# A change to a kernel

A Trainium2 kernel in raw Bass. Each change is traced through the code before it is run; then its result is given, and at the end why.

## The inputs

From the reference program:

~~~python
D_MODEL = 1024
BATCH = 1
SEQ = 256
DEPTH = 2
MLA_HEADS = 16
MLA_Q_RANK = 384
MLA_KV_RANK = 256
MLA_NOPE = 64
MLA_ROPE = 32
MLA_QK = MLA_NOPE + MLA_ROPE
MLA_V = 64
ROPE_THETA = 10000.0
Q_BLOCK = 128
GLA_HEADS = 4
GLA_DK = D_MODEL // 2 // GLA_HEADS
GLA_DV = D_MODEL // GLA_HEADS
GLA_GATE_RANK = 16
GLA_TAU = 16.0
GLA_CHUNK = 64
PEER_HEADS = 8
PEER_NKEYS = 128
PEER_EXPERTS = PEER_NKEYS * PEER_NKEYS
PEER_QDIM = 128
PEER_HALF = PEER_QDIM // 2
PEER_TOPK = 16
PEER_BLOCK = 128
NORM_EPS = 1e-6
N_MLA = (DEPTH + 1) // 2
N_GLA = DEPTH // 2
DEPTH_2 = 1
HEAD_DIM = 64
GRID_W = 64
NA_HEADS = 8
NA_KH_MAX = 8
NA_KW = 16
NA_QCB = NA_KW
NA_SPAN = 2 * NA_KW
SW_HEADS = 8
SW_KV_HEADS = 2
SW_WINDOW = 128
SW_BLOCK = 128
T5_BUCKETS = 32
T5_MAX_DIST = 128
FFN_HIDDEN = -(-8 * D_MODEL // (3 * 256)) * 256
A_W = NA_HEADS * HEAD_DIM
B_QW = SW_HEADS * HEAD_DIM
B_KVW = SW_KV_HEADS * HEAD_DIM
IN_WIDTHS = [A_W, A_W, A_W, B_QW, B_KVW, B_KVW, D_MODEL, D_MODEL]
def setup_inputs(seed=0):
    out = dict(first_inputs(seed))
    for name, value in second_inputs(seed + 1).items():
        if name != "x":
            out[name + "_2"] = value
    return out
def setup_inputs(seed=0):
    import zlib
    import numpy as np
    out = dict(_drawn_inputs(seed))
    spreads = {}
    factors = {'mla_g_q_lat': 4.129,
     'mla_g_kv_lat': 3.557,
     'mla_g_qn': 4.443,
     'mla_g_kn': 4.407,
     'gla_b_g': 7.463,
     'gla_g_on': 4.278,
     'norm_mix_2': 5.561,
     'q_norm_a_2': 8.0,
     'k_norm_a_2': 8.0,
     'rpb_a_2': 6.506,
     'q_norm_b_2': 8.0,
     'k_norm_b_2': 8.0,
     'sink_b_2': 8.0,
     't5_table_2': 8.0,
     'norm_ffn_2': 8.0}
    for name, (base, spread) in spreads.items():
        noise = np.random.default_rng([zlib.crc32(name.encode()), seed]).standard_normal(out[name].shape)
        drawn = base * np.exp(spread * noise) if base else spread * noise
        out[name] = __import__('jax').numpy.asarray(drawn.astype(out[name].dtype))
    for name, factor in factors.items():
        out[name] = (out[name] * factor).astype(out[name].dtype)
    return out
~~~

## The kernel

This version passes the check below. Parts that the changes do not touch are left out, as marked.

~~~python
import math
from contextlib import ExitStack
import numpy as np
import concourse.bass as bass
from concourse import mybir
ALU = mybir.AluOpType
ACT = mybir.ActivationFunctionType
AX_X = mybir.AxisListType.X
F32 = mybir.dt.float32
F32R = mybir.dt.float32r
F16 = mybir.dt.float16
I32 = mybir.dt.int32
U32 = mybir.dt.uint32
P = 128
D = 1024
KD = D // P
T = 256
NT = T // P
# ... lines 19 to 24 left out
H_G, DK_G, DV_G, R_G, TAU, CH = 4, 128, 256, 16, 16.0, 64
# ... lines 26 to 28 left out
H_P, NK, TOPK = 8, 128, 16
SLOTS = H_P * TOPK
GATE_UP = 2.0 ** 14
# ... lines 32 to 52 left out
class Signal:
    def __init__(self, sem):
        self.sem, self.base = sem, 0
    def at(self, n):
        return n + self.base
    def advance(self, n):
        self.base += n
    def claim(self, n):
        part = Signal(self.sem)
        part.base = self.base
# ... lines 63 to 66 left out
        self.sem, self.count = sem, 0
# ... lines 68 to 71 left out
RAW, RING = 4, 3
SKEW, SLOT = 16, 1088
AHEAD = RAW + 1
class Kernel:
    def __init__(self, nc, ctx, dram):
        self.nc, self.ctx, self.dram = nc, ctx, dram
        self.signals, self.named = {}, {}
        self.bank = [ctx.enter_context(nc.psum_tensor(f"bank{i}", [P, 512], F32)) for i in range(8)]
# ... lines 80 to 82 left out
        self.ident = self.sb(ctx, "ident", [P, P])
        self.cols = self.sb(ctx, "cols", [P, N_COLS])
        self.rows = self.sb(ctx, "rows", [P, N_ROWS])
# ... lines 86 to 89 left out
        self.hi = self.sb(ctx, "hi", [P, RING, SLOT], F32R)
        self.lo = self.sb(ctx, "lo", [P, RING, SLOT], F32R)
        self.kept = self.sb(ctx, "kept", [P, KD, T])
        self.part = self.sb(ctx, "part", [P, NT, 2])
# ... lines 94 to 98 left out
        self.hi_done, self.lo_dve, self.lo_pool, self.eaten = (
            ctx.enter_context(nc.semaphore(x)) for x in ("hi_done", "lo_dve", "lo_pool", "eaten"))
        self.slabs, self.lo_at, self.lows = [], [], {self.lo_dve: 0, self.lo_pool: 0}
    def sb(self, ctx, name, shape, dt=F32):
        self.named[name] = self.named.get(name, 0) + 1
        return ctx.enter_context(self.nc.sbuf_tensor(f"{name}_{self.named[name]}", shape, dt))
    def sig(self, name):
        if name not in self.signals:
            self.signals[name] = Signal(self.ctx.enter_context(self.nc.semaphore(name)))
        return self.signals[name]
    def col(self, name):
        a, n = COLS[name]
        return self.cols[:, a:a + n]
    def row(self, name):
        a, n = ROWS[name]
        return self.rows[:, a:a + n]
def add_slab(k, src, x, e, low, skew=(0, 0)):
    k.lows[low] += 1
    k.slabs.append((src, x, e, skew))
    k.lo_at.append((low, k.lows[low]))
def weight_stream(k):
# ... lines 120 to 132 left out
    for l in range(2):
        w = k.dram[f"w_query{l}"]
        for c in range(2):
            for b in range(4):
                add_slab(k, rows_of(w, 2 * b, 2, c * 512, 512), 2, 512, k.lo_dve, (SKEW, SKEW))
# ... lines 138 to 144 stand in the diff
                if c0 == G_LOW:
                    add_slab(k, rows_of(w, 0, KD, c0, R_G), KD, R_G, k.lo_dve)
                else:
                    for b in range(4):
# ... lines 149 to 177 left out
def load_slab(k, sp, n):
    if n >= len(k.slabs):
        return
    if n >= RAW:
        low, value = k.lo_at[n - RAW]
# ... lines 183 to 187 left out
def split_hi(k, act, n):
# ... lines 189 to 194 left out
    act.activation(k.hi[:, n % RING, at_hi:at_hi + x * e], k.raw[:, n % RAW, 0:x * e], ACT.Copy).then_inc(k.hi_done, 1)
def split_lo(k, eng, n):
# ... lines 197 to 200 left out
    eng.tensor_tensor(k.lo[:, n % RING, at_lo:at_lo + x * e], k.raw[:, n % RAW, 0:x * e],
                      k.hi[:, n % RING, at_hi:at_hi + x * e].bitcast(F32), ALU.subtract).then_inc(k.lo_at[n][0], 1)
# ... lines 203 to 206 left out
class Norm:
    def __init__(self, k, gain, raw, row, given=False):
        self.k, self.gain, self.given = k, k.col(gain), given
        self.raw, self.row = [k.bank[i] for i in raw], k.bank[row][:, 0:T]
        self.added = k.sig("no_added").claim(0 if given else 4)
        self.squared = k.sig("no_squared").claim(3 if given else 4)
        self.summed = k.sig("no_summed").claim(1 if given else 0)
        self.meaned, self.rooted = (k.sig(f"no_{x}").claim(1) for x in ("meaned", "rooted"))
        self.raised = k.sig("no_raised").claim(KD // 2)
        self.kept_dve, self.kept_act = (k.sig(f"no_{x}").claim(KD // 4) for x in ("kept_dve", "kept_act"))
        self.spread = k.sig("no_spread").claim(1)
        self.whole, self.hi = (k.sig(f"no_{x}").claim(KD) for x in ("whole", "hi"))
        self.lo = k.sig("no_lo").claim(KD)
    def given_square(self, act, junk, a, c):
        k, half = self.k, slice(c * 512, (c + 1) * 512)
        act.activation(junk[:, a, half], k.h[:, a, half], ACT.Square, scale=D ** -0.5,
                       accum_out=k.part[:, a, c:c + 1]).then_inc(self.squared.sem, 1)
    def given_sum(self, dve, junk):
        k, half = self.k, slice(0, 512)
        dve.tensor_tensor_reduce(out=junk[:, 1, half], in0=k.h[:, 1, half], in1=k.h[:, 1, half], scale=1.0 / D, scalar=0.0,
                                 op0=ALU.mult, op1=ALU.add, accum_out=k.part[:, 1, 0:1]).then_inc(self.summed.sem, 1)
    def given_raise(self, pe, a):
        for c in range(KD):
            last = pe.transpose(self.raw[c // 2][:, c % 2 * T + a * P:c % 2 * T + (a + 1) * P],
# ... lines 231 to 239 stand in the diff
        act.activation(ps, k.h[:, a, c * 512:(c + 1) * 512], ACT.Square, scale=D ** -0.5,
                       accum_out=k.part[:, a, c:c + 1]).then_inc(self.squared.sem, 1)
    def raise_all(self, pe):
        for n in range(KD // 2):
            if n % 2 == 0:
                pe.wait_ge(self.added.sem, self.added.at(n + 2))
# ... lines 246 to 249 left out
            last.then_inc(self.raised.sem, 1)
    def mean(self, dve):
        k = self.k
        dve.wait_ge(self.squared.sem, self.squared.at(3 if self.given else 4))
        if self.given:
            dve.wait_ge(self.summed.sem, self.summed.at(1))
        dve.scalar_tensor_tensor(out=k.mean[:], in0=k.part[:, :, 0], scalar=EPS, in1=k.part[:, :, 1], op0=ALU.add,
                                 op1=ALU.add).then_inc(self.meaned.sem, 1)
# ... lines 258 to 261 left out
    def spread_row(self, pe):
# ... lines 263 to 267 left out
        last.then_inc(self.spread.sem, 1)
# ... lines 269 to 291 left out
        part = k.kept[:, c, :]
        dve.scalar_tensor_tensor(out=part, in0=part, scalar=self.gain[:, c:c + 1], in1=self.row, op0=ALU.mult, op1=ALU.mult)\
           .then_inc(self.whole.sem, 1)
    def high(self, act, c0, c1):
        k = self.k
        for c in range(c0, c1):
            act.wait_ge(self.whole.sem, self.whole.at(c + 1))
            act.activation(k.xh[:, c, :], k.kept[:, c, :], ACT.Copy).then_inc(self.hi.sem, 1)
# ... lines 300 to 304 left out
    def low(self, dve, c0, c1):
        if c0 == 0:
            self.scale(dve, 0)
            self.scale(dve, 1)
        for c in range(c0, c1):
            self.lower(dve, c)
            if c + 2 < KD:
                self.scale(dve, c + 2)
# ... lines 313 to 335 left out
def mla(k, norm, after):
    first_part = k.sig("bd_first_part")
# ... lines 338 to 343 left out
     scored, masked, powered, turned, pt_act, pt_dve, valued, o_done, o_turned, o_hi, o_lo) = (
# ... lines 345 to 351 left out
    with ExitStack() as ctx:
# ... lines 353 to 415 left out
        with k.nc.Block() as block:
# ... lines 417 to 421 left out
                sp.dma_start(k.cols[:], k.dram["cols"]).then_inc(cols_up.sem, 16)
# ... lines 423 to 426 left out
                    sp.dma_start(k.rows[:, 0:at_freq], k.dram["rows"][:, 0:at_freq]).then_inc(rows_up.sem, 16)
# ... lines 428 to 432 left out
            def _(pe):
                def down(g, tiles, n_cols, first, stop):
# ... lines 435 to 440 left out
                    for ps, c0, width, clear in tiles if g else ():
                        for x in range(2):
# ... lines 443 to 445 left out
                            pe.matmul(ps, k.hi[:, r, cols], k.xl[:, kt0 + x], start=False, stop=False,
                                      skip_group_check=True)
# ... lines 448 to 845 left out
            def _(dve):
# ... lines 847 to 1074 left out
                dve.wait_ge(first_part.sem, first_part.at(1))
# ... lines 1076 to 1082 left out
    for x in (pt_act, pt_dve):
        x.advance(H_MLA // 2)
    for x in (o_done, o_turned):
        x.advance(2)
    for x in (o_hi, o_lo):
# ... lines 1088 to 1101 stand in the diff
        self.flat, self.at = flat, 0
    def take(self, n, dt=F32):
        part = self.flat[:, self.at:self.at + n]
# ... lines 1105 to 1129 stand in the diff
        s = spare.take(NT * H_P * 2 * NK).rearrange("p (a h c n) -> p a h c n", a=NT, h=H_P, c=2)
        top = spare.take(G * 2 * TOPK).rearrange("p (g c x) -> p g c x", g=G, c=2)
        at = spare.take(G * 2 * TOPK, U32).rearrange("p (g c x) -> p g c x", g=G, c=2)
        best = spare.take(G * TOPK).rearrange("p (g x) -> p g x", g=G)
        pos = spare.take(G * TOPK, U32).rearrange("p (g x) -> p g x", g=G)
        half = spare.take(2 * G * TOPK, U32).rearrange("p (c g x) -> p c g x", c=2, g=G)
        halff = spare.take(2 * G * TOPK).rearrange("p (c g x) -> p c g x", c=2, g=G)
# ... lines 1137 to 1142 stand in the diff
        atf = k.bank[6][:].rearrange("p (g c x) -> p g c x", g=G, c=2)
        def first_ps(i):
# ... lines 1145 to 1150 stand in the diff
            return k.bank[6 + g % 2]
        def grouped(i):
            return sum(slab_of(g) < i for g in range(GROUPS))
        def gated_before(i):
            return gated.at(i - LEAD)
        with k.nc.Block() as block:
            @block.sync
            def _(sp):
                sp.wait_ge(zeroed.sem, zeroed.at(1))
# ... lines 1160 to 1167 stand in the diff
                    c, b, r = n // 4, n % 4, (s0 + n) % RING
                    if c == 0 and b:
                        norm.ready(pe, 2 * b + 2)
                    pe.wait_ge(k.hi_done, s0 + n + 1)
# ... lines 1172 to 1175 left out
                    for w in range(4 if n else 0):
                        ps = k.bank[4 + 2 * c + w // 2][:, w % 2 * T:(w % 2 + 1) * T]
                        for x in range(2):
# ... lines 1179 to 1181 left out
                            pe.matmul(ps, hi[:, r, cols], k.xl[:, 2 * b + x], start=False, stop=False,
                                      skip_group_check=True)
                    pe.wait_ge(*k.lo_at[s0 + n])
# ... lines 1185 to 1196 left out
                def first(i):
                    r = (u0 + i) % RING
                    if i >= 3:
                        j = i - 3
                        if j > LEAD:
                            pe.wait_ge(gated.sem, gated_before(j))
# ... lines 1203 to 1206 left out
                    if i >= LEAD:
                        for c in range(KD - 1):
                            pe.matmul(k.bank[i % 3][:], hi[:, r, c * P:(c + 1) * P],
                                      k.xx[:, c].rearrange("p s t -> p (s t)"), start=(c == 0), stop=False,
                                      skip_group_check=True)
# ... lines 1212 to 1216 left out
                    pe.wait_ge(*k.lo_at[u0 + i])
# ... lines 1218 to 1221 left out
                    if i >= LEAD:
                        last = pe.matmul(k.bank[i % 3][:], hi[:, r, (KD - 1) * P:KD * P],
                                         k.xx[:, KD - 1].rearrange("p s t -> p (s t)"), start=False, stop=True,
                                         skip_group_check=True)
                    last.then_inc(k.eaten, 1)
                def turn_slots():
                    pe.wait_ge(ranked.sem, ranked.at(1))
# ... lines 1229 to 1235 left out
                    last.then_inc(turned.sem, 1)
                def sums(g):
                    pe.wait_ge(hotted.sem, hotted.at(g + 1))
                    pe.wait_ge(lowered.sem, lowered.at(g + 1))
                    if g >= 2:
                        pe.wait_ge(applied.sem, applied.at(g - 1))
                    for t in range(GROUP):
                        for hot in (hot_h, hot_l):
# ... lines 1244 to 1279 stand in the diff
                first(0)
                pe.wait_ge(keyed.sem, keyed.at(32))
                pe.wait_ge(q_act.sem, q_act.at(2))
                pe.wait_ge(q_dve.sem, q_dve.at(2))
# ... lines 1284 to 1292 left out
                    if i == TURN:
                        turn_slots()
                    if i in GROUP_AT:
                        sums(GROUP_AT[i])
# ... lines 1297 to 1309 stand in the diff
                def turned_query(c):
                    act.wait_ge(k.eaten, s0 + 4 * c + 4)
                    act.activation(qt[:, 4 * c:4 * c + 2].rearrange("p h t -> p (h t)"), k.bank[4 + 2 * c][:], ACT.Copy)\
                        .then_inc(q_act.sem, 1)
# ... lines 1314 to 1318 left out
                def bend(i):
                    g = grouped(i)
                    if i >= LEAD:
                        act.wait_ge(folded.sem, folded.at(i - LEAD + 1))
                    else:
# ... lines 1324 to 1333 stand in the diff
                    act.activation(hidden[:, slab_of(g) + 1:, g * GROUP:(g + 1) * GROUP],
                                   group_ps(g)[:].rearrange("p (t i) -> p i t", t=GROUP)[:, slab_of(g) + 1:], ACT.Copy,
                                   scale=1.0 / GATE_UP).then_inc(spread.sem, 1)
                def low_gates(g):
                    act.wait_ge(hotted.sem, hotted.at(g + 1))
                    if g >= 2:
                        act.wait_ge(summed.sem, summed.at(g - 1))
# ... lines 1341 to 1344 left out
                    last.then_inc(lowered.sem, 1)
                def split_middle(v):
                    if v == 0:
                        act.wait_ge(applied.sem, applied.at(GROUPS))
                    if v > LEAD:
# ... lines 1350 to 1356 stand in the diff
                for n in range(SLABS):
                    if V0 <= n < SLABS - 2:
                        split_middle(n - V0 + 2)
                    if n < SLABS - 1:
# ... lines 1361 to 1370 left out
                    if 0 <= i < NK:
                        bend(i)
                        if i == LEAD - 10:
                            act.wait_ge(raised.sem, raised.at(1))
                            act.activation(gate, gate, ACT.Exp).then_inc(powered.sem, 1)
                        if i == LEAD - 1:
                            low_gates(0)
                            low_gates(1)
                        if i in GROUP_AT:
                            keep_sums(GROUP_AT[i])
                            if GROUP_AT[i] + 2 < GROUPS:
# ... lines 1382 to 1387 stand in the diff
            @block.vector
            def _(dve):
                def ordered(steps):
                    for ins in steps:
                        last = ins
                    k.dve_chain.link(dve, last)
                def turned_query(c):
                    dve.wait_ge(k.eaten, s0 + 4 * c + 4)
                    dve.tensor_copy(qt[:, 4 * c + 2:4 * c + 4].rearrange("p h t -> p (h t)"), k.bank[5 + 2 * c][:])\
                        .then_inc(q_dve.sem, 1)
# ... lines 1398 to 1401 left out
                def top16(rows):
                    ordered(dve.max(m[:, 0:8], v) for v, m, _ in rows)
                    ordered(dve.max_index(i[:, 0:8], m[:, 0:8], v) for v, m, i in rows)
                    ordered(dve.match_replace(v, m[:, 0:8], v, -3.0e38) for v, m, _ in rows)
                    ordered(dve.max(m[:, 8:16], v) for v, m, _ in rows)
# ... lines 1407 to 1413 stand in the diff
                    wide = [P, G, TOPK, TOPK]
                    ordered([dve.tensor_copy(atf, at),
                             dve.tensor_tensor(cand, top[:, :, 0].unsqueeze(3).broadcast_to(wide),
                                               top[:, :, 1].unsqueeze(2).broadcast_to(wide), ALU.add)])
                    top16([(cand[:, g].rearrange("p a b -> p (a b)"), best[:, g], pos[:, g]) for g in range(G)])
                    dve.tensor_tensor(gate, best, best[:, :, 0:1].broadcast_to([P, G, TOPK]), ALU.subtract)\
                       .then_inc(raised.sem, 1)
# ... lines 1421 to 1423 left out
                    for c in range(2):
                        ordered([dve.tensor_tensor(cand, halff[:, c].unsqueeze(3).broadcast_to(wide),
                                                   few.unsqueeze(1).unsqueeze(1).broadcast_to(wide), ALU.is_equal)])
                        ordered([dve.tensor_tensor(cand, cand, atf[:, :, c].unsqueeze(2).broadcast_to(wide), ALU.mult)])
                        ordered([dve.tensor_reduce(expert[:, c], cand, AX_X, ALU.add)])
                    dve.wait_ge(powered.sem, powered.at(1))
                    ordered([dve.tensor_reduce(total, gate, AX_X, ALU.add)])
# ... lines 1431 to 1441 stand in the diff
                def one_hots(g):
                    if g >= 2:
                        dve.wait_ge(lowered.sem, lowered.at(g - 1))
                        dve.wait_ge(summed.sem, summed.at(g - 1))
                    each = numbers.unsqueeze(1).broadcast_to([P, GROUP, NK])
                    dve.tensor_tensor(hot_ps(g)[:].rearrange("p (t i) -> p t i", t=GROUP), each, over(0, g),
                                      ALU.is_equal).then_inc(equal.sem, 1)
                    dve.tensor_tensor(hot_j[:, g % 2], each, over(1, g), ALU.is_equal)
                    dve.wait_ge(equal.sem, equal.at(g + 1))
                    dve.tensor_tensor(hot_h[:, g % 2], hot_ps(g)[:].rearrange("p (t i) -> p t i", t=GROUP), over(2, g),
                                      ALU.mult).then_inc(hotted.sem, 1)
                def fold(i):
                    dve.wait_ge(k.eaten, u0 + i + 1)
                    if i >= LEAD + 2:
                        dve.wait_ge(bent.sem, bent.at(i - 1))
                    dve.tensor_reduce(whole[:, i % 2], k.bank[i % 3][:].rearrange("p (s t) -> p t s", s=2), AX_X, ALU.add)\
                       .then_inc(folded.sem, 1)
                def gate_slab(i):
                    cut = grouped(i) * GROUP
                    dve.wait_ge(bent.sem, bent.at(i + 1))
                    dve.wait_ge(spread.sem, spread.at(grouped(i)))
                    dve.tensor_tensor(hidden[:, i, 0:cut], hidden[:, i, 0:cut], first_ps(i)[:, 0:cut], ALU.mult)\
                        .then_inc(gated.sem, 1)
                def apply(g):
                    dve.wait_ge(bent.sem, bent.at(slab_of(g) + 1))
                    dve.wait_ge(spread.sem, spread.at(g + 1))
                    part = hidden[:, 0:slab_of(g) + 1, g * GROUP:(g + 1) * GROUP]
                    dve.scalar_tensor_tensor(out=part, in0=group_ps(g)[:].rearrange("p (t i) -> p i t", t=GROUP)
                                             [:, 0:slab_of(g) + 1], scalar=1.0 / GATE_UP, in1=part, op0=ALU.mult,
# ... lines 1471 to 1478 stand in the diff
                split_lo(k, dve, s0 + 2)
                norm.low(dve, 6, KD)
                for n in range(RING, Q_SLABS):
                    split_lo(k, dve, s0 + n)
# ... lines 1483 to 1490 left out
                for i in range(LEAD, NK):
# ... lines 1492 to 1501 left out
                    if i >= NK - 2:
                        split_middle(i - NK + 2)
                for v in range(NK):
                    if v + 2 < NK:
# ... lines 1506 to 1527 stand in the diff
        x.advance(4)
    scored.advance(H_P)
    keyed.advance(32)
G_SLABS = 33
LOW_SLAB, K_SLAB, V_SLAB, R_SLAB, O_SLAB = 4, 5, 9, 17, 25
UNITS = ((0, 0), (0, 1), (1, 0), (1, 1))
END_ORDER = ((0, 0), (1, 0), (0, 1), (1, 1))
def gla(k, s0, norm, after):
    first_part = k.sig("bd_first_part")
    names = ("w2", "q_act", "q_dve", "k_act", "k_dve", "low", "made", "folded", "cut", "logged", "summed", "powered",
             "scaled", "v_act", "v_dve", "masked", "weighed", "copied", "selected", "turned", "keyed_act", "keyed_dve",
# ... lines 1539 to 1545 stand in the diff
        qt = k.sb(ctx, "gl_qt", [P, H_G, T])
        kt = k.sb(ctx, "gl_kt", [P, H_G, T])
        low = k.sb(ctx, "gl_low", [R_G, T])
        w2 = k.sb(ctx, "gl_w2", [R_G, H_G * DK_G])
# ... lines 1550 to 1559 left out
        at = k.sb(ctx, "gl_at", [P, N, P])
# ... lines 1561 to 1571 left out
        def rows(n):
# ... lines 1573 to 1579 left out
        with k.nc.Block() as block:
# ... lines 1581 to 1586 left out
            def _(pe):
                def across(g, bank, b):
# ... lines 1589 to 1594 left out
                    for w in range(4 if g else 0):
                        ps = k.bank[bank + w // 2][:, w % 2 * T:(w % 2 + 1) * T]
                        for x in range(2):
# ... lines 1598 to 1600 left out
                            pe.matmul(ps, k.hi[:, r, cols], k.xl[:, 2 * b + x], start=False, stop=False,
                                      skip_group_check=True)
# ... lines 1603 to 1680 left out
                def mix(u):
                    p, a = UNITS[u]
                    for h in (2 * p, 2 * p + 1):
                        cols = slice(h % 2 * DV_G, (h % 2 + 1) * DV_G)
                        last = pe.matmul(k.bank[u][:, cols], at[:, h * NT + a],
                                         v[:, a, h * DV_G:(h + 1) * DV_G], start=True, stop=False,
                                         skip_group_check=True)
                        for n in (2 * a, 2 * a + 1):
                            if n:
                                last = pe.matmul(k.bank[u][rows(n), cols], qd[:, h, n * CH:(n + 1) * CH],
                                                 state[:, n - 1, h], start=False, stop=True, skip_group_check=True)
                    last.then_inc(mixed.sem, 1)
# ... lines 1693 to 1758 left out
            def _(pool):
# ... lines 1760 to 1763 left out
                for r in range(2):
                    part = at[r * CH:(r + 1) * CH, :, r * CH:(r + 1) * CH]
                    k.pool_chain.link(pool, pool.affine_select(out=part, in_=part, compare_op=ALU.is_ge, fill=0.0,
                                                               base=0, pattern=[[0, N], [1, CH]],
                                                               channel_multiplier=-1))
# ... lines 1769 to 1773 left out
                        pool.tensor_tensor(part, part, k.row("on").unsqueeze(1).broadcast_to([P, 2, DV_G]), ALU.mult)\
# ... lines 1775 to 1781 left out
            def _(act):
# ... lines 1783 to 1790 left out
                def high(u):
                    p, a = UNITS[u]
                    act.wait_ge(rolled.sem, rolled.at(u + 1))
                    act.activation(k.xh[:, 4 * p:4 * p + 4, a * P:(a + 1) * P],
                                   k.bank[u][:].rearrange("p (c t) -> p c t", t=P), ACT.Copy).then_inc(y_hi.sem, 1)
# ... lines 1796 to 1798 left out
                for g in range(G_SLABS):
# ... lines 1800 to 1842 left out
                    if g == R_SLAB:
                        act.wait_ge(masked.sem, masked.at(1))
                        act.wait_ge(weighed.sem, weighed.at(1))
                        for r in range(2):
                            half = slice(r * CH, (r + 1) * CH)
# ... lines 1848 to 1870 left out
            def _(dve):
                def link(ins):
                    k.dve_chain.link(dve, ins)
                def gate(u):
# ... lines 1875 to 1990 left out
def second_block(k, s0, norm, after):
    first_part = k.sig("bd_first_part")
# ... lines 1993 to 1998 left out
     ya_done, y_done, y_hi, y_lo, opened) = (k.sig(f"at_{x}" if x in HEAD_STEPS else f"sb_{x}") for x in names)
    qk_hi, qk_lo = k.sig("gl_y_hi"), k.sig("gl_y_lo")
    bias_in = [k.sig(f"sb_bias_in{h}") for h in range(4)]
    end = s0 + B2_SLABS
    with ExitStack() as ctx:
# ... lines 2004 to 2019 left out
        gates = k.sb(ctx, "sb_gates", [P, 4, 2, 512])
# ... lines 2021 to 2035 left out
        def half(h):
# ... lines 2037 to 2062 left out
        with k.nc.Block() as block:
# ... lines 2064 to 2073 left out
            def _(pe):
                def across(g, banks, xh, xl, kt0, first, stop):
# ... lines 2076 to 2081 left out
                    for w in range(4 if g > AQ else 0):
                        ps = k.bank[banks + w // 2][:, w % 2 * T:(w % 2 + 1) * T]
                        for x in range(2):
# ... lines 2085 to 2087 left out
                            pe.matmul(ps, k.hi[:, r, cols], xl[:, kt0 + x], start=False, stop=False,
                                      skip_group_check=True)
# ... lines 2090 to 2546 left out
    bent_up, folded, middle, m_hi, m_lo, stepped, done, stored = (
        k.sig(f"pe_{x}" if x in ("bent", "folded", "m_hi", "m_lo") else f"ff_{x}") for x in names)
    order = ffn_order()
    end = s0 + len(order)
    with ExitStack() as ctx:
        bent = k.sb(ctx, "ff_bent", [P, 2, T])
        mid = k.sb(ctx, "ff_mid", [P, 2, T])
        whole = k.sb(ctx, "ff_whole", [P, 2, 2, T])
        mh = k.sb(ctx, "ff_mh", [P, 2, T], F32R)
        ml = k.sb(ctx, "ff_ml", [P, 2, T], F32R)
# ... lines 2557 to 2560 left out
        def second_ps(a, c):
            return k.bank[4 + 2 * a + c][:]
# ... lines 2563 to 2687 left out
    half = 16
# ... lines 2689 to 2699 left out
    col = {
        "attn0": attn_norm_g[0], "attn1": attn_norm_g[1], "ffn0": ffn_norm_g[0], "ffn1": ffn_norm_g[1],
        "mix2": norm_mix_2[0], "ffn2": norm_ffn_2[0], "q_lat": mla_g_q_lat[0], "kv_lat": mla_g_kv_lat[0],
        "b_g": gla_b_g[0], "one": np.ones(D, np.float32), "eps": np.full(P, EPS, np.float32),
    }
    freq = np.float32(10000.0) ** (-np.arange(HALF, dtype=np.float32) / np.float32(HALF))
    row = {"qn": mla_g_qn[0], "kn": mla_g_kn[0], "on": gla_g_on[0], "qa": q_norm_a_2[0], "ka": k_norm_a_2[0],
           "qb": q_norm_b_2[0], "kb": k_norm_b_2[0], "sink": sink_b_2[0], "freq": freq}
# ... lines 2708 to 2739 left out
    dram = {n: nc.dram_tensor(f"in_{n}", a.shape, mybir.dt.from_np(a.dtype), kind="ExternalInput").ap()
            for n, a in arrays.items()}
# ... lines 2742 to 2745 left out
~~~

## The check

Each version is built for the chip and then run in the instruction-level simulator with its race detector on. The run must end, and the outputs must be finite and agree with the reference within bounds. A version can fail by a data race, a semaphore race, a deadlock, NaN or inf, wrong values, a read of memory that it has not written, or a refusal by the build. The simulator fills memory that was never written with NaN and refuses most reads of bytes that still belong to an earlier tile.

## Change 1, to the kernel above

~~~diff
--- before.py
+++ after.py
@@ -138,7 +138,7 @@
         for i in range(NK):
             add_slab(k, k.dram["peer_u"][l, i], KD, P, k.lo_pool, (0 if i >= LEAD else SKEW, SKEW))
         for i in range(NK):
-            add_slab(k, k.dram["peer_v"][l, i].unsqueeze(1), 1, D, k.lo_dve)
+            add_slab(k, k.dram["peer_v"][l, i].unsqueeze(1), 1, D, k.lo_dve, (0, SKEW))
         if l == 0:
             w = k.dram["gla_w_in"]
             for c0 in (G_Q, G_LOW, G_K, G_V, G_V + 512, G_R, G_R + 512):
@@ -231,9 +231,9 @@
                                 self.k.h[:, a, c * P:(c + 1) * P], self.k.ident[:])
             if a and c % 2:
                 last.then_inc(self.raised.sem, 1)
-    def add(self, dve, a, c, ps):
-        part = self.k.h[:, a, c * 512:(c + 1) * 512]
-        dve.tensor_tensor(part, part, ps, ALU.add).then_inc(self.added.sem, 1)
+    def add(self, dve, a, c, ps, rows=P):
+        part = self.k.h[0:rows, a, c * 512:(c + 1) * 512]
+        dve.tensor_tensor(part, part, ps[0:rows], ALU.add).then_inc(self.added.sem, 1)
     def square(self, act, n, a, c, ps):
         k = self.k
         act.wait_ge(self.added.sem, self.added.at(n + 1))
@@ -1088,14 +1088,24 @@
         x.advance(4)
 OUT_ORDER = ((0, 0), (1, 0), (0, 1), (1, 1), (2, 0), (3, 0), (2, 1), (3, 1))
 GROUP = 4
-GROUPS = T // GROUP
+TS = 32
+TD = T - TS
+ASIDE = P // TS
+PICKS = SLOTS // ASIDE
+STAGED = 8
+GROUPS = TD // GROUP
 Q_SLABS = 8
 U0, V0 = Q_SLABS, Q_SLABS + NK
 SLABS = Q_SLABS + 2 * NK
 TURN, LEAD = 41, 44
 def slab_of(g):
-    return LEAD + g * 5 // 4
+    return LEAD + g * 7 // 5
+BOTH = ("q_act", "q_dve", "summed", "powered", "turned", "gated", "added", "mixed")
 V_ORDER = ((0, 0), (1, 0), (0, 1), (1, 1))
+V_BANK = (4, 5, 6, 7, 3, 2, 0, 1)
+TAIL = 5
+PICK_AT = {14 + 3 * n: n for n in range(PICKS)}
+MERGE_AT = 114
 GROUP_AT = {slab_of(g): g for g in range(GROUPS)}
 class Carver:
     def __init__(self, flat):
@@ -1105,25 +1115,38 @@
         self.at += n
         return part if dt is F32 else part.bitcast(dt)
 def peer(k, l, s0, norm, after):
-    first_part = k.sig("bd_first_part")
     G = NT * H_P
     names = ("q_act", "q_dve", "zeroed", "keyed", "scored", "s_act", "s_dve", "counted", "raised", "powered",
-             "ranked", "turned", "equal", "hotted", "lowered", "summed", "spread", "applied", "bent", "gated", "m_hi", "m_lo", "folded")
+             "ranked", "turned", "equal", "hotted", "lowered", "summed", "spread", "applied", "bent", "gated", "m_hi", "m_lo", "folded",
+             "placed", "mixed", "added", "merged", "halved", "joined", "returned")
     (q_act, q_dve, zeroed, keyed, scored, s_act, s_dve, counted, raised, powered, ranked, turned, equal, hotted,
-     lowered, summed, spread, applied, bent, gated, m_hi, m_lo, folded) = (k.sig(f"pe_{x}") for x in names)
+     lowered, summed, spread, applied, bent, gated, m_hi, m_lo, folded, placed, mixed, added, merged, halved, joined,
+     returned) = (k.sig(f"pg_{x}" if x in BOTH else f"pe_{x}") for x in names)
+    written = [k.sig(f"pe_written{x}") for x in range(2)]
+    picked = [k.sig(f"pe_picked{x}") for x in range(2)]
     hi, lo = k.hi, k.lo
+    aside = k.nc.dram_tensor(f"pe_aside{l}", (NK, NK, TS), F32).ap()
+    v_rows = k.dram["peer_v"].rearrange("l i j d -> (l i j) d")
     u0, v0, end = s0 + U0, s0 + V0, s0 + SLABS
     with ExitStack() as ctx:
-        hidden = k.sb(ctx, "pe_hidden", [P, NK, T])
+        hidden = k.sb(ctx, "pe_hidden", [P, NK, TD])
         hot_j = k.sb(ctx, "pe_hot_j", [P, 2, GROUP, NK], F16)
         hot_h = k.sb(ctx, "pe_hot_h", [P, 2, GROUP, NK], F16)
         hot_l = k.sb(ctx, "pe_hot_l", [P, 2, GROUP, NK], F16)
-        slots = k.sb(ctx, "pe_slots", [P, 4, T])
-        gate_16 = k.sb(ctx, "pe_gate_16", [P, T], F16)
-        mh = k.sb(ctx, "pe_mh", [P, 2, T], F32R)
-        ml = k.sb(ctx, "pe_ml", [P, 2, T], F32R)
+        slots = k.sb(ctx, "pe_slots", [P, 4, TD])
+        gate_16 = k.sb(ctx, "pe_gate_16", [P, TD], F16)
+        middle = k.sb(ctx, "pe_middle", [P, 2, 2, TD], F32R)
         count = k.sb(ctx, "pe_count", [P, NK], I32)
         whole = k.sb(ctx, "pe_whole", [P, 2, T])
+        stage = k.sb(ctx, "pe_stage", [P, 2, STAGED, TS])
+        found = k.sb(ctx, "pe_found", [P, 2, D])
+        sums_aside = k.sb(ctx, "pe_sums_aside", [P, D])
+        picks = k.sb(ctx, "pe_picks", [P, 3, PICKS], I32)
+        seen = k.sb(ctx, "pe_seen", [P, PICKS])
+        weight = k.sb(ctx, "pe_weight", [P, PICKS])
+        low_sums = hidden[:, 0:KD, :]
+        sums_t = hidden[:, KD:2 * KD, :]
+        others = hidden[:, 2 * KD:2 * KD + 14, :].rearrange("p i t -> p (i t)")
         spare = Carver(hidden[:, NK // 2:, :].rearrange("p i t -> p (i t)"))
         qt = spare.take(H_P * T).rearrange("p (h t) -> p h t", h=H_P)
         keys = spare.take(2 * NK)
@@ -1137,6 +1160,10 @@
         expert = spare.take(2 * G * TOPK).rearrange("p (c g x) -> p c g x", c=2, g=G)
         gate = spare.take(G * TOPK).rearrange("p (g x) -> p g x", g=G)
         total = spare.take(G)
+        lane_i = spare.take(1, I32)
+        lane = spare.take(1)
+        number = spare.take(2 * SLOTS).rearrange("p (c x) -> p c x", c=2)
+        packed = spare.take(3 * SLOTS, I32).rearrange("p (c x) -> p c x", c=3)
         cand = s.rearrange("p a h c (x y) -> p (a h) (c x) y", y=TOPK)
         numbers = k.bank[3][:, 0:NK]
         few = k.bank[3][:, 0:TOPK]
@@ -1145,6 +1172,12 @@
             return k.bank[i % 3][:, 0:T]
         def second_ps(a, c):
             return k.bank[4 + 2 * a + c][:]
+        def high_sum(c):
+            return k.bank[V_BANK[c]][:, 0:TD]
+        def low_sum(c):
+            return k.bank[V_BANK[c]][:, TD:2 * TD]
+        def stage_of(i):
+            return stage[:, i // STAGED % 2, i % STAGED]
         def group_ps(g):
             return k.bank[4 + g % 2]
         def hot_ps(g):
@@ -1160,8 +1193,22 @@
                 for c in range(2):
                     sp.dma_start(keys[c * 64:(c + 1) * 64, c * NK:(c + 1) * NK],
                                  k.dram["sub_keys"][l, :, c, :]).then_inc(keyed.sem, 16)
+                def put_aside(b):
+                    sp.wait_ge(bent.sem, bent.at(STAGED * b + STAGED))
+                    sp.dma_start(aside[:, STAGED * b:STAGED * (b + 1), :], stage[:, b % 2])\
+                        .then_inc(written[b % 2].sem, 16)
+                def place_picks():
+                    sp.wait_ge(ranked.sem, ranked.at(2))
+                    for g in range(ASIDE):
+                        sp.dma_start(picks[g * TS:(g + 1) * TS], packed[P - TS:P, :, g * PICKS:(g + 1) * PICKS])\
+                            .then_inc(placed.sem, 16)
                 for n in range(s0 + AHEAD, end + AHEAD):
                     load_slab(k, sp, n)
+                    i = n - u0 - STAGED
+                    if i == TURN + 2:
+                        place_picks()
+                    if 0 <= i < NK and i % STAGED == STAGED - 1:
+                        put_aside(i // STAGED)
             @block.tensor
             def _(pe):
                 def query(n):
@@ -1244,36 +1291,47 @@
                             last = pe.matmul(group_ps(g)[:, t * NK:(t + 1) * NK], hot_j[:, g % 2, t], hot[:, g % 2, t],
                                              start=(hot is hot_h), stop=(hot is hot_l))
                     last.then_inc(summed.sem, 1)
+                def high(v, c):
+                    cols = hi[:, (v0 + v) % RING, c * P:(c + 1) * P]
+                    if v < NK - TAIL:
+                        pe.matmul(k.bank[V_BANK[c]][:, 0:2 * TD], cols, middle[:, v % 2].rearrange("p s t -> p (s t)"),
+                                  start=(v == 0), stop=False, skip_group_check=True)
+                    else:
+                        for s in range(2):
+                            pe.matmul(high_sum(c), cols, middle[:, v % 2, s], start=False, stop=False,
+                                      skip_group_check=True)
+                def low(v, c):
+                    return pe.matmul(high_sum(c) if v >= NK - TAIL else low_sum(c),
+                                     lo[:, (v0 + v) % RING, SKEW + c * P:SKEW + (c + 1) * P], middle[:, v % 2, 0],
+                                     start=False, stop=(v == NK - 1), skip_group_check=True)
                 def second(v):
-                    r = (v0 + v) % RING
                     pe.wait_ge(m_lo.sem, m_lo.at(v + 1))
                     pe.wait_ge(k.hi_done, v0 + v + 1)
-                    for c in range(2):
-                        half = slice(c * 512, (c + 1) * 512)
-                        for a in range(NT):
-                            tok = slice(a * P, (a + 1) * P)
-                            pe.matmul(second_ps(a, c), mh[:, v % 2, tok], hi[:, r, half], start=(v == 0), stop=False)
-                            pe.matmul(second_ps(a, c), ml[:, v % 2, tok], hi[:, r, half], start=False, stop=False)
-                    pe.wait_ge(*k.lo_at[v0 + v])
-                    for c in range(2):
-                        half = slice(c * 512, (c + 1) * 512)
-                        for a in range(NT):
-                            tok = slice(a * P, (a + 1) * P)
-                            last = pe.matmul(second_ps(a, c), mh[:, v % 2, tok], lo[:, r, half], start=False,
-                                             stop=(v == NK - 1))
+                    for part in (range(0, 5), range(5, KD)) if v == 0 else (range(KD),):
+                        for c in part:
+                            if v == 0 and V_BANK[c] < 3:
+                                pe.wait_ge(gated.sem, gated_before(NK - 1 - (NK - 1 - V_BANK[c]) % 3))
+                            high(v, c)
+                        pe.wait_ge(*k.lo_at[v0 + v])
+                        for c in part:
+                            last = low(v, c)
                     last.then_inc(k.eaten, 1)
                 def last_second():
                     v = NK - 1
-                    r = (v0 + v) % RING
                     pe.wait_ge(m_lo.sem, m_lo.at(v + 1))
                     pe.wait_ge(k.hi_done, v0 + v + 1)
                     pe.wait_ge(*k.lo_at[v0 + v])
-                    for n, (a, c) in enumerate(V_ORDER):
-                        half, tok = slice(c * 512, (c + 1) * 512), slice(a * P, (a + 1) * P)
-                        pe.matmul(second_ps(a, c), mh[:, v % 2, tok], hi[:, r, half], start=False, stop=False)
-                        pe.matmul(second_ps(a, c), ml[:, v % 2, tok], hi[:, r, half], start=False, stop=False)
-                        pe.matmul(second_ps(a, c), mh[:, v % 2, tok], lo[:, r, half], start=False, stop=True)\
-                          .then_inc((first_part.sem if n < 3 else k.eaten), 1)
+                    for c in range(KD):
+                        high(v, c)
+                        low(v, c).then_inc((joined.sem if c < KD - 1 else k.eaten), 1)
+                def turn_back():
+                    for a, half in V_ORDER:
+                        pe.wait_ge(added.sem, added.at(4 * half + 4))
+                        tok = slice(a * P, min((a + 1) * P, TD))
+                        for x in range(4):
+                            last = pe.transpose(second_ps(a, half)[0:tok.stop - tok.start, x * P:(x + 1) * P],
+                                                sums_t[:, 4 * half + x, tok], k.ident[:])
+                        last.then_inc(returned.sem, 1)
                 norm.spread_row(pe)
                 for n in range(Q_SLABS):
                     query(n)
@@ -1297,13 +1355,32 @@
                 for v in range(NK - 1):
                     second(v)
                 last_second()
+                turn_back()
                 after.raise_all(pe)
             @block.gpsimd
             def _(pool):
                 pool.memset(keys, 0.0).then_inc(zeroed.sem, 1)
-                pool.iota(count[:], [[1, NK]], base=0, channel_multiplier=0).then_inc(counted.sem, 1)
+                pool.iota(count[:], [[1, NK]], base=0, channel_multiplier=0)
+                pool.iota(lane_i, [[1, 1]], base=TS - P, channel_multiplier=1).then_inc(counted.sem, 1)
                 for i in range(NK):
                     split_lo(k, pool, u0 + i)
+                pool.wait_ge(placed.sem, placed.at(16 * ASIDE))
+                for x in range(2):
+                    pool.wait_ge(written[x].sem, written[x].at(8 * NK // STAGED))
+                for n in range(PICKS):
+                    if n >= 2:
+                        pool.wait_ge(mixed.sem, mixed.at(n - 1))
+                    pool.indirect_dma_start(seen[:, n:n + 1], None, aside.rearrange("j i t -> (j i t)").unsqueeze(1),
+                                            bass.IndirectOffsetOnAxis(ap=picks[:, 1, n:n + 1], axis=0))\
+                        .then_inc(picked[n % 2].sem, 16)
+                    pool.indirect_dma_start(found[:, n % 2], None, v_rows,
+                                            bass.IndirectOffsetOnAxis(ap=picks[:, 0, n:n + 1], axis=0),
+                                            element_offset=l * NK * NK * D)\
+                        .then_inc(picked[n % 2].sem, 16)
+                pool.wait_ge(mixed.sem, mixed.at(PICKS))
+                for g in range(ASIDE - 1):
+                    pool.dma_start(others[P - TS:P, g * D:(g + 1) * D], sums_aside[g * TS:(g + 1) * TS])\
+                        .then_inc(merged.sem, 16)
                 after.roots(pool)
             @block.scalar
             def _(act):
@@ -1324,10 +1401,16 @@
                         act.wait_ge(k.eaten, u0 + i + 1)
                     ps, cut = first_ps(i), g * GROUP
                     made = whole[:, i % 2] if i >= LEAD else ps
+                    b = i // STAGED
+                    if b >= 2 and i % STAGED == 0:
+                        act.wait_ge(written[b % 2].sem, written[b % 2].at(16 * (b // 2)))
+                    if i == NK // 2:
+                        act.wait_ge(placed.sem, placed.at(16 * ASIDE))
+                    last = act.activation(stage_of(i), made[:, TD:T], ACT.Gelu)
                     if cut:
                         last = act.activation(ps[:, 0:cut], made[:, 0:cut], ACT.Gelu)
-                    if cut < T:
-                        last = act.activation(hidden[:, i, cut:], made[:, cut:], ACT.Gelu)
+                    if cut < TD:
+                        last = act.activation(hidden[:, i, cut:], made[:, cut:TD], ACT.Gelu)
                     last.then_inc(bent.sem, 1)
                 def keep_sums(g):
                     act.wait_ge(summed.sem, summed.at(g + 1))
@@ -1350,7 +1433,10 @@
                         act.wait_ge(gated.sem, gated_before(v))
                     if v >= 2:
                         act.wait_ge(k.eaten, v0 + v - 1)
-                    act.activation(mh[:, v % 2], hidden[:, v], ACT.Copy).then_inc(m_hi.sem, 1)
+                    act.activation(middle[:, v % 2, 0], hidden[:, v], ACT.Copy).then_inc(m_hi.sem, 1)
+                def keep_low_sum(c):
+                    act.wait_ge(k.eaten, v0 + NK - TAIL)
+                    act.activation(low_sums[:, c], low_sum(c), ACT.Copy).then_inc(halved.sem, 1)
                 norm.high(act, 0, 4)
                 split_hi(k, act, s0 + 2)
                 norm.high(act, 4, KD)
@@ -1382,6 +1468,10 @@
                                 low_gates(GROUP_AT[i] + 2)
                         if i >= NK - 2:
                             split_middle(i - NK + 2)
+                    v = n - V0
+                    if NK - TAIL <= v < NK - 1:
+                        for c in (2 * (v - NK + TAIL), 2 * (v - NK + TAIL) + 1):
+                            keep_low_sum(c)
                 for n, (a, c) in enumerate(V_ORDER):
                     after.square(act, n, a, c, second_ps(a, c))
                 after.keep_act(act)
@@ -1407,7 +1497,7 @@
                     ordered(dve.max_index(i[:, 8:16], m[:, 8:16], v) for v, m, i in rows)
                 def rank():
                     dve.wait_ge(counted.sem, counted.at(1))
-                    ordered([dve.tensor_copy(numbers, count[:])])
+                    ordered([dve.tensor_copy(numbers, count[:]), dve.tensor_copy(lane, lane_i)])
                     dve.wait_ge(s_act.sem, s_act.at(4))
                     dve.wait_ge(s_dve.sem, s_dve.at(4))
                     top16([(s[:, g // H_P, g % H_P, c], top[:, g, c], at[:, g, c]) for g in range(G) for c in range(2)])
@@ -1431,11 +1521,20 @@
                     ordered([dve.reciprocal(total, total)])
                     dve.tensor_tensor(gate, gate, total.unsqueeze(2).broadcast_to([P, G, TOPK]), ALU.mult)\
                        .then_inc(ranked.sem, 1)
+                    row, col, gates = (x.rearrange("p g x -> p (g x)")
+                                       for x in (expert[:, 0, H_P:], expert[:, 1, H_P:], gate[:, H_P:]))
+                    ordered([dve.scalar_tensor_tensor(out=number[:, 0], in0=row, scalar=float(NK), in1=col, op0=ALU.mult,
+                                                      op1=ALU.add),
+                             dve.tensor_scalar(number[:, 1], row, float(TS), lane, ALU.mult, ALU.add)])
+                    ordered([dve.scalar_tensor_tensor(out=number[:, 1], in0=col, scalar=float(NK * TS), in1=number[:, 1],
+                                                      op0=ALU.mult, op1=ALU.add)])
+                    dve.tensor_copy(packed[:, 2].bitcast(F32), gates)
+                    dve.tensor_copy(packed[:, 0:2], number).then_inc(ranked.sem, 1)
                     dve.wait_ge(turned.sem, turned.at(1))
-                    ordered([dve.tensor_copy(slots[:, 0:2].rearrange("p c t -> p (c t)"), k.bank[6][:]),
-                             dve.tensor_scalar(gate_16[:], k.bank[7][:, 0:T], GATE_UP, None, ALU.mult)])
+                    ordered([dve.tensor_copy(slots[:, 0:2], k.bank[6][:].rearrange("p (c t) -> p c t", c=2)[:, :, 0:TD]),
+                             dve.tensor_scalar(gate_16[:], k.bank[7][:, 0:TD], GATE_UP, None, ALU.mult)])
                     ordered([dve.tensor_copy(slots[:, 2], gate_16[:]),
-                             dve.scalar_tensor_tensor(out=slots[:, 3], in0=k.bank[7][:, 0:T], scalar=GATE_UP,
+                             dve.scalar_tensor_tensor(out=slots[:, 3], in0=k.bank[7][:, 0:TD], scalar=GATE_UP,
                                                       in1=gate_16[:], op0=ALU.mult, op1=ALU.subtract)])
                 def over(x, g):
                     return slots[:, x, g * GROUP:(g + 1) * GROUP].unsqueeze(2).broadcast_to([P, GROUP, NK])
@@ -1471,8 +1570,32 @@
                                              op1=ALU.mult).then_inc(applied.sem, 1)
                 def split_middle(v):
                     dve.wait_ge(m_hi.sem, m_hi.at(v + 1))
-                    dve.tensor_tensor(ml[:, v % 2], hidden[:, v], mh[:, v % 2].bitcast(F32), ALU.subtract)\
+                    dve.tensor_tensor(middle[:, v % 2, 1], hidden[:, v], middle[:, v % 2, 0].bitcast(F32), ALU.subtract)\
                         .then_inc(m_lo.sem, 1)
+                def mix(n):
+                    dve.wait_ge(picked[n % 2].sem, picked[n % 2].at(32 * (n // 2) + 32))
+                    ordered([dve.tensor_tensor(weight[:, n:n + 1], seen[:, n:n + 1], picks[:, 2, n:n + 1].bitcast(F32),
+                                               ALU.mult)])
+                    if n == 0:
+                        dve.tensor_scalar(sums_aside[:], found[:, 0], weight[:, 0:1], None, ALU.mult)\
+                           .then_inc(mixed.sem, 1)
+                    else:
+                        dve.wait_ge(mixed.sem, mixed.at(n))
+                        dve.scalar_tensor_tensor(out=sums_aside[:], in0=found[:, n % 2], scalar=weight[:, n:n + 1],
+                                                 in1=sums_aside[:], op0=ALU.mult, op1=ALU.add).then_inc(mixed.sem, 1)
+                def merge():
+                    dve.wait_ge(merged.sem, merged.at(16 * (ASIDE - 1)))
+                    part = k.h[P - TS:P, NT - 1, :]
+                    for g in range(ASIDE):
+                        ordered([dve.tensor_tensor(part, part, others[P - TS:P, g * D:(g + 1) * D] if g < ASIDE - 1
+                                                   else sums_aside[P - TS:P], ALU.add)])
+                def join(c):
+                    if c < KD - 1:
+                        dve.wait_ge(joined.sem, joined.at(c + 1))
+                    else:
+                        dve.wait_ge(k.eaten, end)
+                    dve.wait_ge(halved.sem, halved.at(c + 1))
+                    dve.tensor_tensor(sums_t[:, c], high_sum(c), low_sums[:, c], ALU.add).then_inc(added.sem, 1)
                 norm.low(dve, 0, 4)
                 split_lo(k, dve, s0 + 1)
                 norm.low(dve, 4, 6)
@@ -1506,22 +1629,36 @@
                         split_middle(v + 2)
                     if v < NK - 2:
                         split_lo(k, dve, v0 + v + RING)
+                    if v in PICK_AT:
+                        mix(PICK_AT[v])
+                    if v == MERGE_AT:
+                        merge()
+                for c in range(KD):
+                    join(c)
                 for n, (a, c) in enumerate(V_ORDER):
-                    if n < 3:
-                        dve.wait_ge(first_part.sem, first_part.at(n + 1))
-                    else:
-                        dve.wait_ge(k.eaten, end)
-                    after.add(dve, a, c, second_ps(a, c))
+                    dve.wait_ge(returned.sem, returned.at(n + 1))
+                    after.add(dve, a, c, second_ps(a, c), P if a == 0 else P - TS)
                 after.keep_dve(dve)
-    first_part.advance(3)
+    placed.advance(16 * ASIDE)
+    merged.advance(16 * (ASIDE - 1))
+    mixed.advance(PICKS)
+    for x in (added, halved):
+        x.advance(KD)
+    joined.advance(KD - 1)
+    returned.advance(len(V_ORDER))
+    for x in written:
+        x.advance(8 * NK // STAGED)
+    for x in picked:
+        x.advance(16 * PICKS)
     for x in (bent, m_hi, m_lo):
         x.advance(NK)
     gated.advance(NK - LEAD - 1)
     folded.advance(NK - LEAD)
     for x in (equal, hotted, lowered, summed, spread, applied):
         x.advance(GROUPS)
-    for x in (zeroed, counted, raised, powered, ranked, turned):
+    for x in (zeroed, counted, raised, powered, turned):
         x.advance(1)
+    ranked.advance(2)
     for x in (q_act, q_dve):
         x.advance(2)
     for x in (s_act, s_dve):
@@ -1539,7 +1676,7 @@
              "added", "carried", "opened", "gained", "mixed", "squared", "rooted", "gated", "rolled", "y_hi", "y_lo")
     (w2_in, q_act, q_dve, k_act, k_dve, low_out, made, folded, cut, logged, summed, powered, scaled, v_act, v_dve, masked,
      weighed, copied, selected, turned, keyed_act, keyed_dve, added, carried, opened, gained, mixed, squared, rooted,
-     gated, rolled, y_hi, y_lo) = (k.sig(f"gl_{x}") for x in names)
+     gated, rolled, y_hi, y_lo) = (k.sig(f"pg_{x}" if x in BOTH else f"gl_{x}") for x in names)
     end = s0 + G_SLABS
     N = H_G * NT
     with ExitStack() as ctx:
~~~

### Trace

1. The hunks in order.
 - V slabs get skew (0, SKEW).
 - `add` gains `rows`.
 - Constants: TS=32, TD=224, PICKS=32, GROUPS=56, `slab_of` 7/5, V_BANK, TAIL, and eight `pg_` semaphores shared with gla.
 - Buffers: `hidden` [P,128,224], `middle`, `stage`, `found`, `sums_aside`, `picks`, `seen`, `weight`, DRAM `aside`. The spare carver gains `lane_i`, `lane`, `number`, `packed`.
 - SP: `put_aside`, `place_picks`.
 - PE: transposed second product in banks 4,5,6,7,3,2,0,1, then `turn_back`.
 - Pool: a second iota, indirect gathers, merge DMAs.
 - Act: stage writes, `written` and `placed` waits, `keep_low_sum`.
 - DVE: packing of the picks, `mix`, `merge`, `join`, `add` from `returned`.
 - Advances: new counts, `first_part` removed. gla uses `pg_` names.

2. Skew and space. A V slab's lo part occupies 16..1039 of SLOT 1088, and `low` reads from SKEW + c*P, so it matches. SBUF per partition: `hidden` falls by 16384 bytes, `slots` by 512, `gate_16` by 64, and mh+ml (4096) become `middle` (3584). Additions are 2048+8192+4096+384+128+128 = 14976 bytes. The net is a fall.

3. Carver. Capacity is 64*224 = 14336 floats. Takes: qt 2048, keys 256, s 4096, top 512, at 512, best 256, pos 256, half 512, halff 512, expert 512, gate 256, total 16, lane_i 1, lane 1, number 256, packed 384; the end is 10386. It fits. `packed` lies at 10002..10385. Since 44*224 = 9856 and 46*224 = 10304, it covers row 108 from column 146, all of row 109, and row 110 columns 0..81 of `hidden`.

4. Stage ring. Act at i=16 (b=2) waits `written[0]` >= 16, which is batch 0; at i=32 (b=4) it waits 32, batches 0 and 2. SP issues batch b after `bent.at(8b+8)`. Each parity has 8 batches, 128 in all, equal to 8*NK//STAGED. The stage activation stands before the one that increments `bent`, on ScalarE, whose queue the Trainium skill (the PSUM page) calls strict FIFO. Closed.

5. Can SP's new waits deadlock? At i=47, SP has loaded slab u0+55 and waits for bend(47), which needs only slabs near 47. At i=43, SP waits `ranked.at(2)` with slab u0+51 loaded. Rank needs `powered`, which act raises at i=34. No cycle is visible.

6. Who reads `packed`, and who overwrites it? DVE writes it last with `dve.tensor_copy(packed[:, 0:2], number).then_inc(ranked.sem, 1)`. SP reads it with `sp.dma_start(picks[...], packed[P - TS:P, :, ...]).then_inc(placed.sem, 16)`, four DMAs. Act guards the spare area with `if i == NK // 2: act.wait_ge(placed.sem, placed.at(16 * ASIDE))`, so bend's own writes to row 64 onwards are held. Is bend the only act writer of those rows?

7. It is not. `keep_sums(g)` writes `hidden[:, slab_of(g) + 1:, g * GROUP:(g + 1) * GROUP]`. For g=0, slab_of(0)=44, so rows 45..127, columns 0..3 are written, on all partitions. That includes row 109 columns 0..3 and row 110 columns 0..3. The flat offsets are 45*224 = 10080..10083 and 10304..10307, which are `packed` elements 78..81 and 302..305, on partitions 96..127 too. The four DMAs read these bytes.

8. What orders keep_sums(0) against those reads? Its only wait is `summed.at(1)`. The chain behind it is PE sums(0), `hotted`, DVE one_hots(0), and the end of rank. That orders the DVE write of `packed` before it, but not the completion of SP's DMA. The four DMAs raise only `placed`. It is waited in two places, by act at i=64 and by pool after all its split_lo calls. `placed` is a new name, so no left-out unchanged line can wait on it. The `written` waits concern other DMAs, and the Trainium skill (the DMA page) says completion is not FIFO per issuing engine.

9. Could timing make it harmless? SP reaches `place_picks` at n=u0+51, after `load_slab`, whose reuse of raw slot n-RAW follows the lo split of slab u0+47. That split writes the ring slot of u0+44, so the DMA issue falls about when first(44) is eaten. keep_sums(0) comes at the same i=44. The two accesses are close in time and unordered. Through i=63 the later groups, such as g=1 at columns 4..7, hit the same rows, still ahead of the `placed` wait. A torn element 78 would be an expert number turned into a gate sum's bits, hence also a possible bad gather index.

10. Gathers. The pool at n>=2 waits `mixed.at(n-1)`, so mix(n-2) is done before `found[:, n % 2]` is refilled. DVE waits 32*(n//2)+32 on the parity semaphore, exactly the two DMAs of each pick so far, and n+2 is not issued earlier. The aside index col*4096 + row*32 + lane matches (j, i, t), and all `written` are awaited first. Closed.

11. Merge. `others` takes 3072 of 14*224 = 3136 floats in rows 16..29. mix(31) runs at v=107, when hidden row 109 is already split, so the rows are dead. The wait is 48 and MERGE_AT is 114. Token rows 96..127 of a=1 match. Closed.

12. Second product. At v=0, bank 0 waits gated_before(126), its last user, and banks 1 and 2 wait for 127 and 125. Banks 4..7 are covered by `applied.at(GROUPS)` through `m_lo`. `high` with start=True covers 448 columns, so the low part accumulates on fresh bits. In the tail, `low` moves to high_sum while act reads low_sum of the same bank. `keep_low_sum` waits v0+NK-TAIL, which is eaten(v=122), yet PE goes on writing those banks for v=123..126. Nothing makes PE wait for `halved`; the bytes are disjoint, but the Trainium skill (the PSUM page) says disjoint columns of one bank and quadrant still collide. That is a second bank-level conflict, met much later.

13. `turn_back` writes bank 4 after added 4, when chunks 0..3 (banks 4..7) have been read; banks 5 and 7 come after added 8. Advances: ranked 2, joined 7, returned 4, gated 83, all as counted. Closed.

14. Weighing. The earliest fault is act's keep_sums(0) write over `packed` while SP's four DMAs read it, with no semaphore between them on any schedule. The PSUM bank sharing in the tail is of the same class. Corrupted picks could give wrong values, but the detector should meet the access first. The forecast is a data race.

Verdict before the run: it fails with a data race (chance of passing: 6 in 100).

### Result

The version failed with a data race.

~~~text
RaceCondition: Single-core race (core 0)
READ(pe_hidden_1) without proper synchronization with prior op WRITE(pe_hidden_1) which is Activation instruction #305, but this READ is only synchronized with Activation instructions through #302. The current op is SDMA packets on HWDGE queue of SP (qSPDynamicHW) engines 0,1,2,3,4,5,6,7,8,9,10,11,12,13,14,15 (#101 on engine 0).
Prior Instruction I-9258 : ACT Activation wait:S[pg_summed]>=1 out=[dt.float32@pe_hidden_1_set+10080:[[28672, 128], [224, 83], [1, 4]]] in=[dt.float32@bank4_set+45:[[512, 128], [1, 83], [128, 4]], 0, 0.00006103515625, 0] func=ActivationFunctionType.Copy  update:S[pe_spread]++1
Current Instruction I-1817 :  SP DMACopy out=[dt.int32@pe_picks_1_set+3072:[[96, 32], [32, 3], [1, 32]]] in=[dt.int32@pe_hidden_1_set+2776882:[[28672, 32], [128, 3], [1, 32]]] queue=qSPDynamicHW mode=Copy oob_is_err=True cce_op=AluOpType.bypass single_packet=False ant_dge_precooked=False  update:S[pe_placed]+=16
~~~

## Trying a fix

Steps 7 and 8 found this fault. Activation #305, waiting `pg_summed` >= 1 and writing offset 10080 of `pe_hidden_1`, is `keep_sums(0)`; I-1817, the copy into `pe_picks_1` that increments `pe_placed`, is one of `place_picks`' four reads of `packed`. ScalarE must await all four before that first write.

~~~diff
--- before.py
+++ after.py
@@ -1414,4 +1414,6 @@
                     last.then_inc(bent.sem, 1)
                 def keep_sums(g):
+                    if g == 0:
+                        act.wait_ge(placed.sem, placed.at(16 * ASIDE))
                     act.wait_ge(summed.sem, summed.at(g + 1))
                     act.activation(hidden[:, slab_of(g) + 1:, g * GROUP:(g + 1) * GROUP],
~~~

ScalarE's queue then holds every spare-area write behind the 64 counts. The new risk is a deadlock: SP first loads slab u0+51, which needs the split of u0+47. SP being ordered after Activation #302, with two activations of bend(44) before #305, makes #302 likely that split, already issued. `ranked` needs nothing later. Step 12's bank sharing in the tail remains and may show next. Chance of passing: 76 in 100.

The patched version failed with a data race.

~~~text
PsumBankConflict: PSUM bank conflict (core 0): Activation READ(bank4) and the earlier PE WRITE(bank4) both use PSUM bank 4, partitions 0-31, and nothing orders them: the earlier instruction is PE instruction #5701 and engine Activation is only synchronized with PE instructions through #5684. Two engines may not access one 2048-byte PSUM bank within the same 32-partition quadrant at the same time, reads included and whether or not their bytes overlap (here partitions 0-127 on PE and 0-127 on Activation): the bank is one single-ported RAM per partition and the hardware does not arbitrate. On trn2 the NEFF runs to completion and NRT reports TRAINIUM_NC_ERROR_TYPE_PSUM_COLLISION (NRT_EXEC_COMPLETED_WITH_ERR, code 1004), a colliding read can return corrupted data and a colliding Activation or DVE write is mostly dropped; measured for every pairing of a PE write, an Activation read or write and a DVE read or write in one block, clean across quadrants and across banks. Order the two with a semaphore wait, or put them on different banks. (neuron-cc's scheduler fences such pairs, in a pass co
~~~

### A second try, on top of the first

The first fault is gone; step 12's, hidden behind it, now shows. The cut message names an Activation read of bank 4 unordered with PE #5701, ScalarE knowing PE only through #5684. `keep_low_sum(0)` waits for `v0 + NK - TAIL`, the end of second(122), but `split_middle(125)` before it waits for second(123), whose end is #5684. Second(124) issues sixteen `high` matmuls, #5685 to #5700, then `low(124, 0)` into bank 4, #5701. The change reads each low half while PE writes the high half of that bank. Each read must precede second(123)'s first write to its bank. A PE wait alone, placed before those writes, would deadlock: the reads stand in iterations 123 to 126, and `split_middle(125)` before them waits for second(123). So all eight reads move to iteration 122, whose `split_middle(124)` needs only second(122), and `high` waits per bank for `halved`.

~~~diff
--- before.py
+++ after.py
@@ -1298,4 +1298,6 @@
                                   start=(v == 0), stop=False, skip_group_check=True)
                     else:
+                        if v == NK - TAIL:
+                            pe.wait_ge(halved.sem, halved.at(c + 1))
                         for s in range(2):
                             pe.matmul(high_sum(c), cols, middle[:, v % 2, s], start=False, stop=False,
@@ -1472,6 +1474,6 @@
                             split_middle(i - NK + 2)
                     v = n - V0
-                    if NK - TAIL <= v < NK - 1:
-                        for c in (2 * (v - NK + TAIL), 2 * (v - NK + TAIL) + 1):
+                    if v == NK - TAIL - 1:
+                        for c in range(KD):
                             keep_low_sum(c)
                 for n, (a, c) in enumerate(V_ORDER):
~~~

Every low half is read between second(122) and second(123)'s write to that bank; `halved` still rises by 8, so `join` and the advance hold. A left-out wait in ScalarE's iteration 122 could deadlock if it needs second(123), but the likely split of slab v0+125 needs only second(122). Joins, transposes and residual adds look ordered. Layer 1 and the later blocks have not been seen to pass. Chance of passing: 80 in 100.

The patched version passed the check.

The run confirms both cures together; neither of the second try's two hunks was run alone, and the patched version was not run on a chip. Tail reads no longer overlap second(124) to `last_second` as before. The wait at `NK // 2` is now redundant. "every spare-area write" is false: `act.activation(gate, gate, ACT.Exp)` runs at i=34. "must precede" is too strong: reads ordered after a bank's last write by the second product, and before `join`, would serve. Both forecasts guessed at left-out waits.

## Why change 1 failed

The rule for `packed` is from the Trainium skill (the DMA page): only the full completion semaphore shows that a DMA is done. Before the change no DMA read these rows as `packed`. A chip could be harmed (not run): the picks would take gate sums in place of gates or expert numbers.

The second rule is from the Trainium skill (the PSUM page): a PE write and a ScalarE read of one bank and quadrant need an order, even on disjoint bytes. Before the change the second product kept no low half for ScalarE to read while PE went on.

The trace in hindsight. The forecast was right. Step 8 decided it, on step 7's overlap: `packed` elements 302 to 305 are what g=1 reads, the pair reported; elements 78 to 81 belong to g=2.

Step 12 says PE goes on writing those banks "for v=123..126"; `last_second` also writes them at v=127.

Step 9's timing rests on left-out waits; the result shows the write first in that run.

Step 12's second fault was real: the first try's run met it once the first race was closed. The patched version does not have it.

To carry over. When a DMA's source is carved from a buffer that other code reuses, list every writer of those rows, strided writes across many rows included, and check that each is ordered against the DMA, for instance before the DMA is issued or, directly or through a chain of waits, after its full completion count. For PSUM, check that the accesses of two engines to one bank and quadrant, reads included, are ordered, whether or not their bytes overlap.
